# A change to a kernel

A Trainium2 kernel in Tile. Each change is traced through the code before it is run; then its result is given, and at the end why.

## The inputs

From the reference program:

~~~python
D_MODEL = 1024
BATCH = 1
SEQ = 1024
DEPTH = 1
RET_HEADS = 4
RET_DK = 256
RET_DV = 512
RET_CHUNK = 128
RET_QK_W = RET_HEADS * RET_DK
RET_V_W = RET_HEADS * RET_DV
ATT_GROUPS = ((128, 1), (512, 4), (2048, 16))
N_ATT_GROUPS = len(ATT_GROUPS)
ATT_HEADS_PER_GROUP = 4
ATT_HEAD_DIM = 128
ATT_GROUP_W = ATT_HEADS_PER_GROUP * ATT_HEAD_DIM
N_ATT_HEADS = N_ATT_GROUPS * ATT_HEADS_PER_GROUP
REL_BUCKETS = 32
REL_MAX_DIST = 2048
D_FF = 4 * D_MODEL
N_BRANCHES = 2
RMS_EPS = 1e-6
GN_EPS = 1e-5
ROPE_BASE = 10000.0
IN_SIZES = ([RET_QK_W, RET_QK_W, RET_V_W, RET_V_W]
            + [ATT_GROUP_W] * (3 * N_ATT_GROUPS)
            + [D_MODEL] * N_BRANCHES)
IN_COLS = sum(IN_SIZES)
IN_OFFSETS = [sum(IN_SIZES[:i + 1]) for i in range(len(IN_SIZES) - 1)]
kernel_name = "hybrid_retention_dilated_attn_block"
_drawn_inputs = setup_inputs
def setup_inputs(seed: int = 0) -> dict:
    key = jax.random.key(seed)
    ks = jax.random.split(key, 18)
    nrm = jax.random.normal
    f32 = jnp.float32
    return {
        "x": nrm(ks[0], (BATCH, SEQ, D_MODEL), f32),
        "c": nrm(ks[1], (BATCH, D_MODEL), f32),
        "w_ada": nrm(ks[2], (DEPTH, D_MODEL, 6 * D_MODEL), f32) * D_MODEL ** -0.5,
        "b_ada": nrm(ks[3], (DEPTH, 6 * D_MODEL), f32) * 0.02,
        "norm1_g": 1.0 + 0.02 * nrm(ks[4], (DEPTH, D_MODEL), f32),
        "w_in": nrm(ks[5], (DEPTH, D_MODEL, IN_COLS), f32) * D_MODEL ** -0.5,
        "rel_bias": nrm(ks[6], (REL_BUCKETS, N_ATT_HEADS), f32) * 0.5,
        "ret_gn_g": 1.0 + 0.02 * nrm(ks[7], (DEPTH, RET_V_W), f32),
        "ret_gn_b": 0.02 * nrm(ks[8], (DEPTH, RET_V_W), f32),
        "w_ret_out": nrm(ks[9], (DEPTH, RET_V_W, D_MODEL), f32) * RET_V_W ** -0.5,
        "w_att_out": nrm(ks[10], (DEPTH, ATT_GROUP_W, D_MODEL), f32) * ATT_GROUP_W ** -0.5,
        "w_o": nrm(ks[11], (DEPTH, D_MODEL, D_MODEL), f32) * D_MODEL ** -0.5,
        "norm2_g": 1.0 + 0.02 * nrm(ks[12], (DEPTH, D_MODEL), f32),
        "w_ff1": nrm(ks[13], (DEPTH, D_MODEL, D_FF), f32) * D_MODEL ** -0.5,
        "w_ff2": nrm(ks[14], (DEPTH, D_FF, D_MODEL), f32) * D_FF ** -0.5,
        "norm_f_g": 1.0 + 0.02 * nrm(ks[15], (D_MODEL,), f32),
    }
def setup_inputs(seed=0):
    import zlib
    import numpy as np
    out = dict(_drawn_inputs(seed))
    spreads = {}
    factors = {'norm1_g': 5.291,
     'ret_gn_g': 21.418,
     'ret_gn_b': 21.525,
     'norm2_g': 13.749,
     'norm_f_g': 21.063,
     'rel_bias': 14.762}
    for name, (base, spread) in spreads.items():
        noise = np.random.default_rng([zlib.crc32(name.encode()), seed]).standard_normal(out[name].shape)
        drawn = base * np.exp(spread * noise) if base else spread * noise
        out[name] = __import__('jax').numpy.asarray(drawn.astype(out[name].dtype))
    for name, factor in factors.items():
        out[name] = (out[name] * factor).astype(out[name].dtype)
    return out
~~~

## The kernel

This version passes the check below. Parts that the changes do not touch are left out, as marked.

~~~python
import itertools
import math
from contextlib import ExitStack
import numpy as np
import concourse.bass as bass
import concourse.tile as tile
from concourse import mybir
from concourse._compat import with_exitstack
F32 = mybir.dt.float32
F32R = mybir.dt.float32r
AF = mybir.ActivationFunctionType
ALU = mybir.AluOpType
AX = mybir.AxisListType
P = 128
D = 1024
S = 1024
NK = D // P
H = 4
C = 128
NC = S // C
# ... lines 21 to 61 left out
                raw = self.pool.tile([P, 1024], F32, tag="raw", name=f"raw{i}")
# ... lines 63 to 106 left out
def block_kernel(ctx, tc, io, stop=None, dbg=None):
# ... lines 108 to 113 left out
    wraw = ctx.enter_context(tc.tile_pool(name="wraw", bufs=3))
    whl = ctx.enter_context(tc.tile_pool(name="whl", bufs=3))
    PS = {}
    def banks(single):
# ... lines 118 to 121 left out
        PS["p"] = PS["ctx"].enter_context(tc.tile_pool(name=f"psum{PS['i']}", bufs=2, space=bass.MemoryType.PSUM,
                                                       reuse_waits="tile"))
        PS["n"] = 8 if single else 4
        PS["mm"], PS["first"] = 2, {}
    banks(True)
    def ps_mm(name):
        return PS["first"].pop("mm", None) or PS["p"].tile([P, 2, 512], F32, tag="mm", bufs=PS["mm"], name=name)
    def ps_s(name, shape=(P, 512)):
        return PS["first"].pop("s", None) or PS["p"].tile(list(shape), F32, tag="s", bufs=PS["n"], name=name)
    def ps_ac(name, j):
        tag = f"ac{j % 4}"
        return PS["first"].pop(tag, None) or PS["p"].tile([P, 512], F32, tag=tag, bufs=1, name=name)
    def banks_pv(order):
        banks(False)
        PS["n"], PS["mm"] = 2, 1
        for t in order:
            PS["first"][t] = ps_mm("mmf") if t == "mm" else ps_s("sf") if t == "s" else ps_ac(t + "f", int(t[2]))
    def banks_sc():
        banks(False)
        PS["first"]["s"] = ps_s("sf")
# ... lines 142 to 144 left out
    a1 = cst.tile([P, NK], F32, name="a1")
    a2 = cst.tile([P, NK], F32, name="a2")
    dsh = cst.tile([P, NK // 2], F32, name="dsh")
    pad = cst.tile([P, 2 * NK], F32, name="ng2")
    ng2 = pad[:, :NK]
# ... lines 150 to 163 left out
    def mm3(outs, w, xs, first, last, skip=False):
        wh, wl = w
        for o, (xh, xl) in zip(outs, xs):
            nc.tensor.matmul(o, wl, xh, start=first, stop=False, skip_group_check=skip)
# ... lines 168 to 176 left out
    class Blocks:
# ... lines 178 to 202 left out
        def flush(self):
            if self.low:
                _, _, t, src = self.low
                self.low = None
                nc.vector.tensor_sub(t[:, 512:], src, fv(t[:, :512]))
        def mm(self, q, n, ms=range(4)):
            if self.low and self.low[:2] == (q, n):
                self.flush()
            bank = BANK[n]
            ps = self.ps.setdefault(q, [None] * 4)
            if ps[bank] is None:
                ps[bank] = ps_s(f"{self.name}p{q}{bank}")
            t, kind = self.w[q, n]
            for m in ms:
                mm3([ps[bank]], (t[:, m * P:m * P + P], t[:, 512 + m * P:512 + m * P + P]), [self.x[OPERAND[n], m]],
                    m == 0 and n not in ("12", "s4", "22"), m == 3, True)
            if ms[-1] == 3 and self.kept(kind):
                self.slots.append(kind)
        def post(self, q, n):
            a, d, b, c = self.ps[q]
            if n == "11":
                self.t[q] = self.temps(f"{self.name}t{q}")
                nc.scalar.copy(self.t[q][0], a)
                return
            u, v = self.t[q]
            if n == "s1":
                nc.scalar.copy(v, d)
                self.held.add(q)
            elif n == "s2" and q in self.held:
                nc.vector.tensor_sub(u, u, b)
                nc.vector.tensor_add(v, v, u)
                self.out(q, "22", c, v)
            elif n == "s2":
                nc.vector.tensor_sub(u, u, b)
                nc.vector.tensor_sub(v, c, u)
                self.out(q, "22", v, d)
            elif n == "12":
                self.out(q, "11", a)
            elif n == "22":
                self.out(q, "21", c, u)
            elif n == "s4":
                self.out(q, "12", u, d)
        def run(self, items, sums, before=lambda q, n: None, after=lambda q, n: None, ahead=(), lazy=False):
            items_ahead = lambda i: i + 1 < len(items) and items[i + 1][1] in ahead
            for i, (q, n) in enumerate(items):
                before(q, n)
                self.mm(q, n)
                if n in ahead:
                    self.post(q, n)
                while sums and len(self.slots) > 1:
                    self.prep(sums.pop(0))
                if not items_ahead(i) and not (lazy and sums):
                    self.flush()
                if n not in ahead and n != "s1":
                    self.post(q, n)
                after(q, n)
    r0 = ExitStack()
    right0 = r0.enter_context(tc.tile_pool(name="right0", bufs=1, side="right"))
    cb = right0.tile([P, 1024], F32, name="cb")
    hpool_ctx = ExitStack()
    hpool = hpool_ctx.enter_context(tc.tile_pool(name="hpool", bufs=1))
    hh = [hpool.tile([P, S], F32R, name=f"hh{k}") for k in range(NK)]
    hl = [hpool.tile([P, S], F32R, name=f"hl{k}") for k in range(NK)]
    def halves(h, l):
        return [(h[:, :512], l[:, :512]), (h[:, 512:], l[:, 512:])]
    hx = [halves(hh[k], hl[k]) for k in range(NK)]
    decay = right0.tile([P, H * C], F32, name="decay")
    cs = right0.tile([P, 2, S], F32, name="cossin")
    x_ctx = ExitStack()
    xpool = x_ctx.enter_context(tc.tile_pool(name="xpool", bufs=1, reuse_waits="tile"))
    def x4(name, dt=F32):
        return xpool.tile([P, 1024], dt, tag="x", bufs=26, name=name)
    xt = [x4(f"xt{k}") for k in range(NK)]
    rb1 = x4("rb1")
    onehot = [x4("onehot0"), x4("onehot1")]
    rows = [x4("rows"), onehot[1][:, 384:]]
    brow_d = [dram.tile([12, 384], F32, name=f"browd{g}") for g in range(3)]
    bias_d = [[dram.tile([P, 384], F32, name=f"biasd{g}_{a}") for a in range(4)] for g in range(3)]
    early = {}
    def early_load(k):
# ... lines 283 to 289 stand in the diff
        for b in range(nb):
            nc.tensor.matmul(ss[:, b:b + 1], acc[:, b * P:(b + 1) * P], ones, start=True, stop=True)
        if meanwhile:
            meanwhile()
        return rstd_of(ss[:, :nb], name, pool)
    def rstd_of(ss, name, pool):
        nb = ss.shape[1]
        rs = pool.tile([P, 8], F32, tag="rs", bufs=2, name=name + "rs")
        nc.vector.tensor_scalar(rs[:, :nb], ss, 1.0 / D, RMS_EPS, op0=ALU.mult, op1=ALU.add)
        nc.gpsimd.tensor_tensor(rs[:, :nb], rs[:, :nb], mhalf[:, :nb], op=ALU.pow)
        return rs
    def rstd_bcast(rs, b0, nb, name):
        rb = ps_s(name + "rb")
        for b in range(nb):
            nc.tensor.matmul(rb[:, b * P:(b + 1) * P], rs[:, b0 + b:b0 + b + 1].to_broadcast([P, P]),
                             ident, start=True, stop=True)
        return rb[:, :nb * P]
# ... lines 307 to 313 stand in the diff
    def startup(issue, prepare, limits):
        limits = iter(limits)
        first["release"] = lambda: issue(next(limits))
        crow, orow = x4("crow")[:1], x4("orow")[:1, :P]
# ... lines 318 to 350 stand in the diff
        mod1(1, (SC1,))
        h1_low(0)
        first["lows"].pop(0)()
        mod1(1, (SH1,))
    def bias_rows(g):
        ps = ps_s(f"pb{g}")[:12, :384]
        nc.tensor.matmul(ps, rel[:33], bias_cut(onehot, g)[:33], start=True, stop=True)
        r = bias_cut(rows, g)[:12]
        nc.scalar.copy(r, ps)
    def bias_out(g):
        for a in range(4):
            src = brow_d[g][4 * g + a:4 * g + a + 1]
            nc.sync.dma_start(bias_d[g][a], src.to_broadcast([P, 384]))
    def mod1(k, parts=(SC1, SH1)):
        for i in parts:
            i += k
            t = early[i]
            nc.vector.scalar_tensor_tensor(t, t, 1.0, cb, op0=ALU.mult, op1=ALU.mult, accum_out=mods[:, i:i + 1])
    def mod_prep(i):
        def prep(raw):
            nc.vector.scalar_tensor_tensor(raw, raw, 1.0, cb, op0=ALU.mult, op1=ALU.mult,
                                           accum_out=mods[:, i:i + 1])
            nc.vector.tensor_add(mods[:, i:i + 1], mods[:, i:i + 1], vec[:, VC_BADA + i:VC_BADA + i + 1])
        return prep
    def mod_load(i):
        return io["w_ada"][i], mod_prep(i)
    def h1_mods(k):
        sh = mods[:, SH1 + k:SH1 + k + 1]
        nc.vector.tensor_add(sh, sh, vec[:, VC_BADA + SH1 + k:VC_BADA + SH1 + k + 1])
        nc.vector.scalar_tensor_tensor(a1[:, k:k + 1], mods[:, SC1 + k:SC1 + k + 1], bs1[:, k:k + 1],
                                       vec[:, VC_N1 + k:VC_N1 + k + 1], op0=ALU.add, op1=ALU.mult)
    def h1_scale(k, j=None):
        ts = slice(0, S) if j is None else slice(512 * j, 512 * j + 512)
        t = xt[k][:, ts]
        nc.vector.scalar_tensor_tensor(t, t, a1[:, k:k + 1], rb1 if j is None else first["rb"][j],
                                       op0=ALU.mult, op1=ALU.mult)
        nc.scalar.activation(hh[k][:, ts], t, AF.Identity, bias=mods[:, SH1 + k:SH1 + k + 1])
    def h1_low(k):
        nc.vector.scalar_tensor_tensor(hl[k], xt[k], mods[:, SH1 + k:SH1 + k + 1], fv(hh[k]),
                                       op0=ALU.add, op1=ALU.subtract)
    def proj_mm(ps, w, ks=range(NK), order=range(NK)):
        outs = ps if isinstance(ps, list) else [ps[:, 0, :], ps[:, 1, :]]
        for i in ks:
            mm3(outs, wk(w, order[i]), hx[order[i]], i == 0, i == NK - 1)
    def proj_gen(ps, w):
        for k in range(NK):
            proj_mm(ps, w, [k])
            yield
    def at(gen, n, call):
        for i, _ in enumerate(gen):
            if i == n:
                call()
            yield
    def drain(gen):
        for _ in gen:
            pass
    def weave(main, n, fill, m, lag=0, rest=True):
        done = 0
        for i, _ in enumerate(main):
            while i >= lag and done * (n - lag) < (i + 1 - lag) * m:
                next(fill, None)
                done += 1
        if rest:
            drain(fill)
    ret_ctx = ExitStack()
    R = {}
    def open_ret():
        x_ctx.close()
        R["p"] = ret_ctx.enter_context(tc.tile_pool(name="ret", bufs=1, reuse_waits="tile"))
        R["j"] = j_tile(2)
        for n in R_SMALL:
            R[n] = r_small(n, "00")
        R["state"] = R["p"].tile([P, 2, DV], F32, name="state")
        R["sh"] = R["p"].tile([P, 2, DV], F32R, name="stateh")
        R["sl"] = R["p"].tile([P, 2, DV], F32R, name="statel")
    R_SMALL = {"sm": ([P, C], F32, 1), "kh": ([P, 2, P], F32R, 1), "kl": ([P, 2, P], F32R, 1), "smh": ([P, C], F32R, 2),
               "sml": ([P, C], F32R, 2)}
    def r_small(n, name):
        if n in R:
            return R.pop(n)
        shape, dt, bufs = R_SMALL[n]
# ... lines 432 to 445 left out
    def copy_block():
        if copies:
            d, src, n, j = copies.pop(0)
            nc.sync.dma_start(d[n][j], io[src][WB[n], j])
            if n == "s3":
                quarter_sums(d, io[src], j)
# ... lines 452 to 474 left out
    NG = H * NC
    qk_d = [dram.tile([P, 4, S], F32, name=f"qkd{h}") for h in range(H)]
    v_d = [dram.tile([P, NC, 2, DV], F32, name=f"vd{h}") for h in range(H)]
    def fetch_qk(i):
        h, c = divmod(i, NC)
# ... lines 480 to 487 left out
    def fetch_v(i):
        h, c = divmod(i, NC)
# ... lines 490 to 508 left out
    def s_kt(i):
        p = R["p"]
        g = i
        h, c = divmod(g, NC)
        t = hd["j", g]
        ps = ps_s(f"sT{h}{c}")
# ... lines 515 to 519 left out
        pk = ps_s(f"kT{h}{c}", (P, 2, P)) if c < NC - 1 else None
# ... lines 521 to 524 left out
    def s_halves(g):
        h, c = divmod(g, NC)
# ... lines 527 to 542 left out
    def on_T(h, c):
        po = ps_s(f"oT{h}{c}", (P, 4, P))
        on = hd["o", h, c]
        if c == 0:
            hd["on", h] = [etile(f"on{h}{e}") for e in range(4)]
# ... lines 548 to 566 left out
    def norm_bias(g):
        h, c = divmod(g, NC)
# ... lines 569 to 572 left out
    def normed(g):
        h, c = divmod(g, NC)
        po, _, gr = hd["o", h, c]
        nb = hd.pop("nb")
        on = R["p"].tile([P, DV], F32, tag="on", bufs=2, name=f"onm{h}{c}")
        nc.scalar.activation(on, po, AF.Identity, scale=gr, bias=nb)
        hd["o", h, c] = on
    def silu(h, e):
        hd["srg", h, e] = etile(f"srg{h}{e}")
        nc.scalar.activation(hd["srg", h, e], flat(hd["rgp"]), AF.Silu)
    def chunk(h, c, ahead, w=None):
        p = R["p"]
        g = NC * h + c
# ... lines 586 to 589 left out
        if g == 2:
            first["release"]()
        if c == 7 and h in (1, 2):
            hd["sums"] = result_sums(slice(2 * h - 2, 2 * h))
# ... lines 594 to 621 left out
        if c < NC - 1:
# ... lines 623 to 629 left out
        elif c < NC - 1:
# ... lines 631 to 638 left out
        po = ps_s(f"o{h}{c}")
# ... lines 640 to 644 left out
        if c < NC - 1:
# ... lines 646 to 652 left out
        if g > 1:
            on_T(*divmod(g - 2, NC))
# ... lines 655 to 666 left out
        if c < NC - 1:
# ... lines 668 to 679 left out
    va_d = [dram.tile([S, 512], F32, name=f"vad{g}") for g in range(3)]
    aq_d = {(p, g, a): dram.tile([P, S], F32, name=f"aqd{p}{g}{a}") for p in range(2) for g in range(3) for a in range(2)}
    h12_d = [dram.tile([P, 2, 512], F32, name=f"h12d{m}") for m in range(4)]
    av = {}
    def av_k(g, k, w):
        ws = slice((k % 2) * 512, (k % 2) * 512 + 512)
        if k == 0:
            av[g] = [ps_s(f"av{g}{c}") for c in range(NC)]
# ... lines 688 to 693 left out
        for group in groups:
            for c in range(NC):
                for x, j in group:
                    nc.tensor.matmul(av[g][c], x[k][:, c * C:(c + 1) * C], w[j][:, ws], start=k == 0 and (x, j) == parts[0],
                                     stop=k == NK - 1 and (x, j) == parts[2], skip_group_check=True)
        for c in range(NC) if k == NK - 1 else ():
            if c % 2 == 0:
                t = x4(f"avo{g}{c}")
# ... lines 702 to 704 left out
    def split_first(raw):
# ... lines 706 to 708 left out
        first["lows"].append(lambda: nc.vector.tensor_sub(lo, raw, fv(hi)))
        return hi, lo
    split_first.weight = True
    def av_first(kk):
        def body(ahead, w):
            for k in (2 * kk, 2 * kk + 1):
                if k == 0:
                    for j, rb in enumerate(first["rb"]):
                        nc.scalar.copy(rb1[:, 512 * j:512 * j + 512], rb)
                if k % 2 == 0:
                    ahead(1)
                if k + 1 < NK:
                    h1_mods(k + 1)
                    h1_scale(k + 1)
                    if first["lows"]:
                        first["lows"].pop(0)()
                        h1_low(k + 1)
                        if k + 2 < NK:
                            mod1(k + 2)
                    elif k + 2 < NK:
# ... lines 729 to 736 left out
                if k == 3:
                    first["release"]()
# ... lines 739 to 750 left out
                if k == NK - 1:
# ... lines 752 to 754 left out
                    sh = mods[:, SH1:SH1 + NK].rearrange("p (m j) -> p m j", j=2)
# ... lines 756 to 763 left out
    def sums_of_h(name):
        low = None
        for m in range(4):
            k = 2 * m + 1
            e, o = xt[2 * m], xt[k]
# ... lines 769 to 782 left out
            if name != "t4":
                t = x4(f"xa{name}{m}", F32R)
# ... lines 785 to 792 left out
    ABW = io["w_av"]
    def avb_tile(n, part, name):
        if n in (2, 4, 6) or n > 11:
            return x4(name, F32R)
        return whl.tile([P, 1024], F32R, tag="w" + part, name=name)
    def avb_load(m):
        AB["w", m] = x4(f"abr{m}")
# ... lines 800 to 813 left out
    def avb_fetch(i, j):
        n = ABSEQ[i]
        raw = AB["w", i, j] = cs[:, j] if n == "s3" else x4(f"abr{n}{j}")
# ... lines 817 to 822 left out
        if j is not None and ABSEQ[m] in ("s1", "s2", "s4"):
# ... lines 824 to 827 left out
        nc.scalar.activation(hi, raw, AF.Copy, scale=sign)
# ... lines 829 to 833 left out
        if j is not None and ABSEQ[m] in ("s1", "s2"):
            avb_sum(j, {"s1": "s2", "s2": "s4"}[ABSEQ[m]])
    def avb_mm(i, m):
# ... lines 837 to 844 left out
        for p in range(4):
            if m == 0 and i > 0:
                avb_post(i - 1, p)
            if new and m == 0:
                AB["ps", bank, p] = ps_s(f"av{bank}{p}")
            xh, xl = (z[:, p * P:p * P + P] for z in XA[x, m])
            mm3([AB["ps", bank, p]], (xh, xl), [(wh, wl)], new and m == 0, m == 3, True)
    def avb_post(i, p):
        n = ABSEQ[i]
        ps = AB["ps", VPLAN[n][2], p]
        if n == "11":
            AB["r", p] = x4(f"abr{p}")
# ... lines 857 to 874 left out
    def av_blocks(ahead):
        def tables():
            nc.sync.dma_start(cs, io["cossin"])
            nc.sync.dma_start(decay, io["decay"])
# ... lines 879 to 909 left out
    def a_load(q, part):
        pair = PAIRS[q]
        src = io[{"g": "w_gate2", "a": "w_aq", "s": "w_rg2"}.get(pair[0]) or f"w_r{pair[1]}"]
        i = 2 * pair[1] + pair[2] if pair[0] == "a" else pair[-1]
        if q == 0 or q % 2 == 0 and part == 2:
            r = x4(f"wa{q}{part}")
        else:
            r = wraw.tile([P, 1024], F32, tag="raw", name=f"wa{q}{part}")
        nc.sync.dma_start(r, src[2 * i + part - 1])
        BA.raw[q, part] = r
    def a_place(kind, name):
        return x4(name, F32R) if kind == "x" else whl.tile([P, 1024], F32R, tag=kind, name=name)
    def a_two(name):
        t = x4(name)
# ... lines 924 to 927 left out
    def a_out(q, n, x, y=None):
        pair = PAIRS[q]
        if q not in OA:
            OA[q] = [x4(f"qa{q}{i}") for i in range(2)]
# ... lines 932 to 939 left out
        f = {"g": AF.Sigmoid, "s": AF.Silu}.get(pair[0], AF.Copy)
# ... lines 941 to 956 left out
    def rotate(q):
        _, t, h = PAIRS[q]
        u, v = BA.t[q]
        for hf in range(2):
            hs = slice(512 * hf, 512 * hf + 512)
# ... lines 962 to 969 left out
    srg_d = [[dram.tile([P, S], F32, name=f"srgd{h}{i}") for i in range(2)] for h in range(H)]
    gate_d = [dram.tile([P, S], F32, name=f"gated{i}") for i in range(16)]
    BA = Blocks("qa", XA, ["x"] * 4 + ["wh", "wl"] * 3, lambda kind: True, a_place, a_two, a_temps, a_out)
    def queries_keys(ahead):
# ... lines 974 to 979 left out
        def before(q, n):
            if n == ORDER[0] and q + 2 < NA:
                for part in (1, 2):
                    a_load(q + 2, part)
# ... lines 984 to 1015 left out
    def v_place(i, part, j):
        name = f"vw{part}{i}{j}"
        return whl.tile([P, 1024], F32R, tag="w" + part, name=name) if i % 3 == 1 and i < 13 else x4(name, F32R)
# ... lines 1019 to 1034 left out
    def v_mm(i, p):
# ... lines 1036 to 1038 left out
        if new:
            V["ps", bank, p] = ps_s(f"v{bank}{hp}{p}")
# ... lines 1041 to 1044 left out
    def v_post(i, p):
        hp, n = VSEQ[i]
        ps = V["ps", VPLAN[n][2], p]
        if n == "11":
            V["r", p] = x4(f"vr{hp}{p}", F32R)
# ... lines 1050 to 1057 left out
        if n != "s4" and i > len(VSEQ) - 4:
            t = x4(f"vo{i}{p}", F32R).rearrange("p (a b) -> p a b", a=2)
        elif n != "s4":
            t = wraw.tile([P, 2, DV], F32R, tag="raw", name=f"vo{i}{p}")
# ... lines 1062 to 1071 left out
    later_mods = [G1 + k for k in range(NK)] + [SH2 + k for k in range(NK)] + \
                 [SC2 + k for k in range(NK)] + [G2 + k for k in range(NK)]
    def later_mod(b, j):
        t = cs[:, b]
        nc.vector.scalar_tensor_tensor(t, t, 1.0, cb, op0=ALU.mult, op1=ALU.mult, accum_out=mods[:, j:j + 1])
        nc.vector.tensor_add(mods[:, j:j + 1], mods[:, j:j + 1], vec[:, VC_BADA + j:VC_BADA + j + 1])
    MODS = {"next": 0}
    def mod_fetch(i):
        if i < len(later_mods):
            nc.sync.dma_start(cs[:, i % 2], io["w_ada"][later_mods[i]])
# ... lines 1082 to 1086 left out
    def values(ahead):
        last = len(VSEQ) - 1
        for i, (hp, n) in enumerate(VSEQ):
            if i + 2 <= last:
                v_load(i + 2)
            for p in range(4):
# ... lines 1093 to 1108 left out
                if i == last - 2 and p == 3:
                    first["release"]()
# ... lines 1111 to 1125 left out
    for kk in range(4):
        steps.add(av_first(kk), [(io["w_av"][kk], split_first)], manual=True)
# ... lines 1128 to 1130 left out
    r_loads = {(0, 0): [io["w_rg"][0]], (H - 1, 7): [io["w_ak"][4]]}
    for t in range(1, 2 * H):
        r_loads[(t // 2, 2) if t % 2 else (t // 2 - 1, 7)] = [io["w_rg"][t]]
    for h in range(H):
        for c in range(NC):
# ... lines 1136 to 1139 left out
    A = {"later": []}
# ... lines 1141 to 1157 left out
    def tok(g, blk):
        return slice(128 * blk, 128 * blk + 128)
    def keys(g, blk):
        if g == 0 and blk > 0 or g == 1 and blk % 2 == 1:
            return slice(128 * (blk - 1), 128 * (blk + 1))
# ... lines 1163 to 1216 left out
    def scores_gen(pair, g, a):
# ... lines 1218 to 1221 left out
        for bank in SB[g]:
            ps = ps_s(f"sc{pair}{g}{a}{bank[0]}")
# ... lines 1224 to 1250 left out
    def scores_end(pair, g, a):
# ... lines 1252 to 1264 left out
        for blk in range(8):
            v = pslice(g, t, blk)[0]
            nc.scalar.activation(v, v, AF.Exp, bias=ng[:, blk:blk + 1], accum_out=st[:, g, blk, 2 + a:3 + a])
# ... lines 1268 to 1276 left out
    def v_fetch(pair, g):
        for j in range(2):
            if g == 0:
                A["v", g, j] = [A["r1"].tile([P, S], F32R, tag="att", bufs=8, name=f"vl{pair}{g}{j}")]
# ... lines 1281 to 1284 left out
    def vs_high(pair, g, j):
        if g == 0:
            hi = A["r1"].tile([P, S], F32R, tag="att", bufs=8, name=f"vh{pair}{g}{j}")
# ... lines 1288 to 1311 left out
    def stats_out(pair, g):
        if g == 1:
            A["stn"] = A["p"].tile([P, 3, 8, 4], F32, tag="stn", name=f"stn{pair}")
        d = dram.tile([S, 4], F32, name=f"std{pair}{g}")
# ... lines 1316 to 1320 left out
    def weights(pair):
# ... lines 1322 to 1343 left out
        ds = [dram.tile([S, 2], F32, name=f"wtd{pair}{g}") for g in (1, 2)]
# ... lines 1345 to 1363 left out
    def pv_tr(pair, g, a, bank):
        p, t = A["p"], A["P", g, a]
        pt = ps_s(f"pt{pair}{g}{a}{bank[0]}")
# ... lines 1367 to 1374 left out
    def pv_mm(pair, g, a, bank, pt, accs):
# ... lines 1376 to 1382 left out
        for i, q, k, n in runs:
            cs = slice(i * 128, (i + n) * 128)
            hf = q // 4
            first = hf not in accs
            if first:
# ... lines 1388 to 1390 left out
            nc.tensor.matmul(o, v[1], ph[:, cs], start=first, stop=False, skip_group_check=True)
            nc.tensor.matmul(o, v[0], pl[:, cs], start=False, stop=False, skip_group_check=True)
            nc.tensor.matmul(o, v[0], ph[:, cs], start=False, stop=True, skip_group_check=True)
    def pv_end(pair, g, a, acc, hf):
        sumt = A["P", 0, a][:, :1024]
        if g == 0:
            nc.scalar.copy(sumt[:, 512 * hf:512 * hf + 512], acc)
        else:
            n = 2 * g
            sv = sumt.rearrange("p (i r) -> p r i", r=2 * n)[:, n * hf:n * hf + n]
            nc.vector.tensor_add(sv, acc.rearrange("p (r i) -> p r i", r=n), sv)
        if g == 2 and hf == 1:
            h = 2 * pair + a
            ah = A["r1"].tile([P, S], F32R, tag="att", bufs=8, name=f"ah{h}")
            al = A["r1"].tile([P, S], F32R, tag="att", bufs=8, name=f"al{h}")
# ... lines 1406 to 1430 left out
    def weave_pv(main, n, pair, parts, ahead, last=None):
        first = A.get(("at", pair), 0)
        if first == 0:
# ... lines 1434 to 1437 left out
        A["at", pair] = first + parts
        lead = 2 if first == 0 else 1
        done = 0
        for y in range(parts):
# ... lines 1442 to 1445 left out
            for call in calls.get(first + y, ()):
                call()
        drain(main)
        if first + parts == NPV:
# ... lines 1450 to 1466 left out
    def att_step(pair, i):
        g, a = combos[i]
        def body(*args):
# ... lines 1470 to 1473 left out
            if i > 0:
                last = combos[i - 1]
                weave(gen, NK, scores_gen(pair, *last), len(SB[last[0]]), lag=2)
            elif pair == 0:
# ... lines 1478 to 1480 left out
                on_T(H - 1, NC - 2)
                on_T(H - 1, NC - 1)
                drain(gen)
                u_final(H - 1)
                for add in result_sums(slice(4, 8)):
# ... lines 1486 to 1488 left out
            else:
                weave_pv(gen, NK, 0, 10, args[0], lambda: k_split(pair, g, a, ps))
# ... lines 1491 to 1503 left out
    def cover_step(pair, n):
        i = COVER[pair][n]
        def body(*args):
# ... lines 1507 to 1529 left out
            else:
                weave_pv(gen, NK, pair, 20 if pair else (16, 14)[n - 2], args[0])
                t = A["r1"].tile([P, S], F32, tag="att", bufs=8, name=f"g0{i}s")
# ... lines 1533 to 1535 left out
    for pair in range(2):
        for i, (g, a) in enumerate(combos):
            steps.add(att_step(pair, i),
                      ([] if i == pair == 0 else [wsplit(io["w_ak"][g * 4 + 2 * pair + a])]) +
                      ([(aq_d[pair, *combos[i - 1]], q_prep(pair, *combos[i - 1]))] if i > 0 else []),
                      manual=i == 0)
        for n in range(len(COVER[pair])):
            more = [(aq_d[pair, *combos[-1]], q_prep(pair, *combos[-1]))] if n == 0 else []
            steps.add(cover_step(pair, n), more + [wsplit(io["w_gate"][len(COVER[0]) * pair + n])], manual=n > 0)
# ... lines 1545 to 1547 left out
    def gate_step(ahead, w):
        ps = ps_mm("gate9")
        weave_pv(proj_gen(ps, w), NK, 1, 20, ahead)
# ... lines 1551 to 1553 left out
        t = G["p"].tile([P, S], F32, tag="g1", bufs=8, name="g11")
# ... lines 1555 to 1559 left out
    def gate_load(b, j):
        G[b, j] = G["p"].tile([P, S], F32, tag=f"g{b}", bufs=8, name=f"g{b}{j}")
        nc.sync.dma_start(G[b, j], gate_d[8 * b + j])
    steps.add(gate_step, [wsplit(io["w_gate"][len(COVER[0] + COVER[1])])], manual=True)
    def open_mh():
        hpool_ctx.close()
        G["mh"] = mh_ctx.enter_context(tc.tile_pool(name="mh", bufs=1, reuse_waits="tile"))
        nc.vector.scalar_tensor_tensor(a2, mods[:, SC2:SC2 + NK], 1.0, vec[:, VC_N2:VC_N2 + NK],
                                       op0=ALU.add, op1=ALU.mult)
        G["mp"] = mh_ctx.enter_context(tc.tile_pool(name="mp", bufs=1, reuse_waits="tile"))
        sh = mods[:, SH2:SH2 + NK].rearrange("p (m j) -> p m j", j=2)
# ... lines 1571 to 1638 left out
    def r_place(i, part, s):
        name = f"rw{part}{i}{s}"
        if i == 0:
            return G["p"].tile([P, 1024], F32R, tag="g0", bufs=8, name=name)
        if i % 3 == 1:
            return whl.tile([P, 1024], F32R, tag="w" + part, name=name)
# ... lines 1645 to 1650 left out
    def r_mm(i, p):
# ... lines 1652 to 1654 left out
        if new and bank != "c":
            Q["ps", bank, p] = ps_s(f"ro{bank}{p}")
        hi, lo = Q["w", i, p // 2]
        for m in range(4):
            k = slice(512 * (p % 2) + m * P, 512 * (p % 2) + m * P + P)
            mm3([Q["ps", bank, p]], (hi[:, k], lo[:, k]), [Q["x", i, m]], new and m == 0, m == 3, True)
    def r_post(n, p):
        ps = Q["ps", RPLAN[n][2], p]
        if n == "11":
            Q["r", 2 * p] = G["p"].tile([P, S], F32, tag="g0", bufs=8, name=f"ret{2 * p}")
        if n == "s1":
            Q["r", 2 * p + 1] = G["p"].tile([P, S], F32, tag="g0", bufs=8, name=f"ret{2 * p + 1}")
# ... lines 1667 to 1683 left out
    def r_final(blk, p):
        i, hf = 2 * p + int(blk[0]) - 1, int(blk[1]) - 1
        hs = slice(512 * hf, 512 * hf + 512)
# ... lines 1687 to 1694 left out
    def r_split(blk, p):
        i, hf = 2 * p + int(blk[0]) - 1, int(blk[1]) - 1
        m = G[1, i][:, 512 * hf:512 * hf + 512]
        if blk == "21":
            t = A["r1"].tile([P, S], F32R, tag="att", bufs=8, name=f"m{i}{hf}")
# ... lines 1700 to 1706 left out
    def ret_out(ahead):
        banks(True)
        for p in range(4):
            Q["ps", "c", p] = ps_s(f"roc{p}")
# ... lines 1711 to 1746 left out
    for j in range(4):
        steps.add(att_out_step(j), [wsplit(io["w_att_out"][j])])
    steps.add(ret_out, manual=True)
    def x1_load(f, src=None):
        t = G["p"].tile([P, S], F32, tag="g0", bufs=8, name=f"x1{'r' if src else ''}_{f}")
        nc.sync.dma_start(t, (src or io["xT"])[f])
        G["x1", f] = t
    def norm_acc(x, f, key, pool):
        n = x.shape[1]
        if f == 0:
            acc = pool.tile([P, 512], F32, tag="nacc", bufs=2, name=f"acc{key}")[:, :n]
            nc.scalar.activation(acc, x, AF.Square)
            G["acc", key] = acc
        else:
            sq = pool.tile([P, 512], F32, tag="nsq", bufs=2, name=f"sq{key}{f}")[:, :n]
            nc.scalar.activation(sq, x, AF.Square)
            (nc.vector if f == 7 else nc.gpsimd).tensor_add(G["acc", key], G["acc", key], sq)
    def wo_step(hf, f):
        def body(w):
# ... lines 1766 to 1774 left out
            hs = slice(512 * hf, 512 * hf + 512)
            ps = ps_s(f"wo{hf}{f}")
# ... lines 1777 to 1779 left out
            if hf == 1 and f == 0:
                G["rs"] = rstd_rows(G["acc", "n20"], "n20", G["mp"])
            if hf == 1 and f == 1:
                G["rb"] = rstd_bcast(G["rs"], 0, 4, "n20")
# ... lines 1784 to 1790 left out
    x1_d = [dram.tile([P, S], F32, name=f"x1d{f}") for f in range(8)]
# ... lines 1792 to 1795 left out
    def h2_first(ks):
# ... lines 1797 to 1799 left out
        for k in ks:
            t = G["x1", k][:, :512]
            nc.vector.scalar_tensor_tensor(t, t, a2[:, k:k + 1], G["rb"], op0=ALU.mult, op1=ALU.mult)
# ... lines 1803 to 1808 left out
        if ks[-1] == NK - 1:
            low()
    for hf in range(2):
        for f in range(8):
            steps.add(wo_step(hf, f), [wsplit(io["w_o"][f])])
# ... lines 1814 to 1817 left out
    a_d = {t: dram.tile([P, S], F32, name=f"ad{t}") for t in range(8 * NS, 2 * NQ)}
    xs_d = [dram.tile([P, 7, 4, 512], F32, name=f"xsd{c}") for c in range(NS)]
    def w1_load(q, part):
        if q < 2:
            t = G["p"].tile([P, 1024], F32, tag="g1", bufs=8, name=f"w1r{q}{part}")
        elif q < 3:
            t = wraw.tile([P, 1024], F32, tag="raw", name=f"w1r{q}{part}")
        else:
            t = G["p"].tile([P, 1024], F32, tag="g0", bufs=8, name=f"w1r{q}{part}")
        nc.sync.dma_start(t, io["w_ff1"][2 * q + part - 1])
        BF.raw[q, part] = t
# ... lines 1829 to 1839 left out
    def f_out(q, n, x, y=None):
        if ("out", q) not in M:
            M["out", q] = [G["p"].tile([P, S], F32, tag="g0", bufs=8, name=f"a{2 * q + i}") for i in range(2)]
# ... lines 1843 to 1849 left out
        nc.scalar.activation(o, o, AF.Square)
# ... lines 1851 to 1859 left out
    def a_sums(q, part):
        e, o = M["out", q]
        r = A["r1"].tile([P, 2, 512], F32, tag="att", bufs=8, name=f"as{q}{part}")
        if part == 0:
# ... lines 1864 to 1871 left out
        nc.sync.dma_start(xs_d[c][:, 3 + 2 * part:5 + 2 * part, m], r)
    BF = Blocks("f", X, ["g1"] * 4 + ["att*"] * 4 + ["att"] * 2 + ["att*"] * 2 + ["wh", "wl"] * 3,
                lambda kind: kind in ("att", "wh", "wl"), f_place, f_sums, f_temps, f_out)
    def x_split(name, m, src, pool, tag, bufs, k=None):
# ... lines 1876 to 1887 left out
    def ff1(ahead):
        def t_(k, half):
            return G["x1", k][:, 512 * half:512 * half + 512]
        def norm(k):
            t = t_(k, 1)
            nc.vector.scalar_tensor_tensor(t, t, a2[:, k:k + 1], G["rb"], op0=ALU.mult, op1=ALU.mult)
        BF.mm(0, "11", range(3))
        G["rs"] = rstd_rows(G["acc", "n21"], "n21", G["mp"], lambda: BF.prep((2, "11"), (2, "s1")))
# ... lines 1896 to 1898 left out
        G["rb"] = rstd_bcast(G["rs"], 0, 4, "n21")
# ... lines 1900 to 1964 left out
        for k in range(NK):
            del G["x1", k]
        for part in (1, 2):
            w1_load(3, part)
        sums = [(q, n) for q in range(2, NQ) for n in ORDER]
        items = sums[:4] + [(0, "22"), (1, "22")] + sums[4:]
        def before(q, n):
            if (q, n) == (2, "22"):
                for part in (1, 2):
                    w1_load(4, part)
            if q > 2 and n == ORDER[0] and q + 2 < NQ:
                for part in (1, 2):
                    w1_load(q + 2, part)
# ... lines 1978 to 1980 left out
        late = {(q + 1, n): (q, part) for q in range(Q0, Q0 + 4 * NS) for part, n in enumerate(("11", "s1"))}
# ... lines 1982 to 2001 left out
    def b_tiles(name):
        return (G["p"].tile([P, S], F32R, tag="g1", bufs=8, name=name + "h"),
                A["r1"].tile([P, S], F32R, tag="att", bufs=8, name=name + "l"))
    def b_raw(c, b, s):
# ... lines 2006 to 2008 left out
        nc.sync.dma_start(t, io["w_ff2s"][(4 * c + ("11", "12", "21", "22").index(b)) * 2 + s])
# ... lines 2010 to 2018 left out
    def b_load(i):
        for j in range(2):
# ... lines 2021 to 2025 left out
            lo = A["r1"].tile([P, S], F32R, tag="att", bufs=8, name=f"b{i}{j}l")
            nc.sync.dma_start(fv(lo), src)
            B["x", i, j] = lo
    def b_x(i, j):
        lo = B["x", i, j]
        hi = G["p"].tile([P, S], F32R, tag="g1", bufs=8, name=f"b{i}{j}h")
# ... lines 2032 to 2053 left out
    def b_mm(i, p):
        c, n = SEQ[i]
        bank = PLAN[n][1]
        if n in ("11", "s1", "12"):
            B["ps", bank, p] = ps_s(f"f2{bank}{i}{p}")
# ... lines 2059 to 2068 left out
    def second_ahead(n):
        if n == "11":
            nc.vector.tensor_scalar_mul(ng2, mods[:, G2:G2 + NK], -1.0)
# ... lines 2072 to 2090 left out
    def ff2_blocks(ahead):
        for i, (c, n) in enumerate(SEQ):
# ... lines 2093 to 2101 left out
            if i == len(SEQ) - 2:
                first["release"]()
# ... lines 2104 to 2124 left out
    def ff2(c, j):
        def body(w):
            xs = [halves(*M["a", 4 * c + k]) for k in range(4)]
            for f in range(2):
                i = 2 * j + f
                ps = [ps_s(f"f2{c}{i}{hf}") for hf in range(2)]
# ... lines 2131 to 2146 left out
    def ff2_last(r, j):
        t0, n = RUNS[r]
        hs = slice(t0, t0 + n)
        def body():
            for i in (2 * j, 2 * j + 1):
                ps = ps_s(f"f2l{r}{i}")[:, :n]
# ... lines 2153 to 2175 left out
    def fin_rows(r):
        G["rs", r] = rstd_rows(G["acc", f"nf{r}"], f"nf{r}", G["mp"])
    def fin_bcast(r):
        G["rb", r] = rstd_bcast(G["rs", r], 0, RUNS[r][1] // P, f"nf{r}")
    def fin_out(r, tiles):
        t0, n = RUNS[r]
        hs = slice(t0, t0 + n)
        for i in tiles:
# ... lines 2184 to 2186 left out
            nc.vector.scalar_tensor_tensor(o[:, i % 2, :], G["x1", i][:, hs], vec[:, VC_NF + i:VC_NF + i + 1],
                                           G["rb", r], op0=ALU.mult, op1=ALU.mult)
            if i % 2 == 1:
                nc.sync.dma_start(io["out"][i - 1:i + 1].rearrange("f p t -> p f t")[:, :, hs], o)
# ... lines 2191 to 2201 left out
    for c in range(2 * NS, 7):
        for j in range(4):
            steps.add(ff2(c, j), [wsplit(io["w_ff2"][4 * (c - 2 * NS) + j])] + behind)
            behind = [(a_d[4 * c + 4 + j], a_prep(4 * c + 4 + j))]
    for r in range(3):
        for j in range(4):
            steps.add(ff2_last(r, j), behind + [(io["w_ff2"][28 - 8 * NS + j], last_prep(j))] if r == 0 else [])
            behind = []
    steps.run(startup)
    mh_ctx.close()
    gate_ctx.close()
    right_ctx.close()
    PS["ctx"].close()
def _cols(w):
    k, n = w.shape
    return np.ascontiguousarray(w.reshape(k // P, P, n // P, P).transpose(2, 1, 0, 3)).reshape(n // P, P, -1)
def _pairs(w):
    k, n = w.shape
    t = w.reshape(k // 256, 2, P, n // 256, 2, P).transpose(3, 4, 2, 1, 0, 5)
    return np.ascontiguousarray(t).reshape(n // P, P, -1)
def _k4(w):
    k = w.shape[0]
    t = w.reshape(k // 512, 4, P, 4, 2, P).transpose(0, 3, 2, 4, 1, 5)
    return np.ascontiguousarray(t).reshape(k // 512 * 4, P, 1024)
def _quads(w):
    k = w.shape[0]
    t = w.reshape(k // 1024, 4, 2, P, 2, 2, 2, P).transpose(0, 6, 2, 4, 3, 5, 1, 7)
    return np.ascontiguousarray(t).reshape(-1, P, 1024)
def _blocks(w):
    t = _quads(w).reshape(2, 4, 2, P, 1024).transpose(1, 3, 0, 2, 4)
    return np.ascontiguousarray(t.reshape(4, P, 4, 1024).transpose(0, 2, 1, 3))
def _vblocks(w):
    t = w.reshape(4, 2, P, 2, 2, 512).transpose(4, 1, 2, 3, 0, 5)
    return np.ascontiguousarray(t.reshape(4, P, 4, 1024).transpose(0, 2, 1, 3))
def _vcols(w, width):
    n = w.shape[1] // width
    kk = 1024 // width
    t = w.reshape(NK // kk, kk, P, n, width).transpose(3, 0, 2, 1, 4)
    return np.ascontiguousarray(t).reshape(n * (NK // kk), P, 1024)
def _vec(v):
    return np.asarray(v).reshape(-1, P).T
def _constants():
    f = np.float32
    half = 128
    inv = (f(10000.0) ** (-np.arange(half, dtype=f) / f(half))).astype(f)
    ang = inv[:, None] * np.arange(S, dtype=f)[None, :]
    cossin = np.stack([np.cos(ang), np.sin(ang)], axis=1).astype(f)
    cst = np.zeros((P, CS_W), f)
    decay = np.zeros((P, H * C), f)
    cst[:, CS_ID:CS_ID + P] = np.eye(P, dtype=f)
    i = np.arange(C, dtype=np.float64)
    for h in range(H):
        lg = math.log(GAMMA[h])
        decay[:, h * C:(h + 1) * C] = \
            np.where(i[None, :] >= i[:, None], np.exp(-lg * (i[:, None] + 1)), 0.0) / 16.0
        cst[:, CS_KDEC + h] = np.exp(lg * (C - 1 - i)) / 16.0
        cst[:, CS_EPS + h] = GN_EPS * np.exp(-2 * lg * (i + 1))
    cst[:, CS_ONE] = 1.0
    cst[:, CS_MH:CS_MH + 8] = -0.5
    def bucket(d):
        large = 16 + (np.log(np.maximum(d, 1).astype(f) / f(16)) / f(math.log(2048 / 16)) * f(16)).astype(np.int32)
        return np.where(d < 16, d, np.minimum(large, 31))
    onehot = np.zeros((33, 3, 384), f)
    y = np.arange(384)
    m = 255 - y
    for g, (win, dil) in enumerate(GROUPS):
        if g < 2:
            ok, dist = (m >= 0) & (m <= 128), np.clip(m, 0, 128) * dil
        else:
            ok, dist = (m >= 0) & (m <= 127) & (m % 2 == 0), np.clip(m, 0, 127) // 2 * dil
        onehot[bucket(dist), g, y] = 1.0
        onehot[32, g, ~ok] = NEG
    return {"cossin": cossin, "cst": cst, "decay": decay, "onehot": onehot.reshape(33, -1)}
def pack(x, c, w_ada, b_ada, norm1_g, w_in, rel_bias, ret_gn_g, ret_gn_b,
         w_ret_out, w_att_out, w_o, norm2_g, w_ff1, w_ff2, norm_f_g):
    A = np.asarray
    w = A(w_in)[0]
    att = w[:, 6144:10752].reshape(1024, 3, 3, 512)
    rg = w[:, 4096:6144].reshape(1024, 4, 512)
    gates = lambda js: np.concatenate([w[:, 10752 + P * j:10752 + P * j + P] for j in js], axis=1)
# ... lines 2282 to 2288 stand in the diff
             _vec(A(ret_gn_g)[0]), _vec(A(ret_gn_b)[0])], axis=1)),
        "rel_bias": A(rel_bias),
        "w_rq": _pairs(w[:, 0:1024]),
        "w_rk": _pairs(w[:, 1024:2048]),
        "w_rv": _vblocks(w[:, 2048:4096]),
        "w_rg": _cols(rg[:, :, :256].reshape(1024, 1024)),
        "w_rg2": _pairs(rg[:, :, 256:].reshape(1024, 1024)),
        "w_aq": _pairs(att[:, :, 0].reshape(1024, 1536)),
        "w_ak": _cols(att[:, :, 1].reshape(1024, 1536)),
        "w_av": _vcols(att[:, :, 2].reshape(1024, 1536), 512),
        "w_gate": _cols(gates(i for c in COVER for i in c)),
        "w_gate2": _pairs(gates(GATES)),
        "w_ret_out": _blocks(A(w_ret_out)[0]),
        "w_att_out": _k4(A(w_att_out)[0]),
        "w_o": _cols(A(w_o)[0]),
        "w_ff1": _pairs(A(w_ff1)[0]),
        "w_ff2": _k4(np.concatenate([A(w_ff2)[0, :512], A(w_ff2)[0, 3584:]])),
        "w_ff2s": _quads(A(w_ff2)[0, 512:3584]),
    }
    a.update(_constants())
    return a
def kernel(**inputs):
    import concourse.bacc as _bacc
    from concourse.bass_utils import run_bass_kernel_spmd as _run
    packed = pack(**inputs)
    nc = _bacc.Bacc("TRN2", target_bir_lowering=False, num_devices=1, dynamic_dma_scratch_size=1024)
    arrays, io = {}, {}
    for name, a in packed.items():
        arrays[f"in_{name}_dram"] = a
        io[name] = nc.dram_tensor(f"in_{name}_dram", a.shape, mybir.dt.from_np(a.dtype), kind="ExternalInput").ap()
    io["out"] = nc.dram_tensor("out_0_dram", (NK, P, S), F32, kind="ExternalOutput").ap()
    with tile.TileContext(nc) as tc:
        block_kernel(tc, io)
    r = _run(nc, [arrays], core_ids=[0])
    out = r.results[0]["out_0_dram"].reshape(D, S)
    return np.ascontiguousarray(out.T).reshape(1, S, D)
~~~

## The check

Each version is built for the chip and then run in the instruction-level simulator with its race detector on. The run must end, and the outputs must be finite and agree with the reference within bounds. A version can fail by a data race, a semaphore race, a deadlock, NaN or inf, wrong values, a read of memory that it has not written, or a refusal by the build. The simulator fills memory that was never written with NaN and refuses most reads of bytes that still belong to an earlier tile. Tile gives a tile its slot at its first write; tiles of one tag take their slots in the order in which the code first writes them, while other ready work may be reordered; a deadlock over slots is found when the kernel is built. The race detector takes semaphore waits and drains, with what follows from them, as order. Queue order serves between TensorE's matmuls and transposes, except in the row-tile case below; on another engine it does not order a compute instruction's write after an earlier compute instruction's read, whatever the distance. It also counts as data races, when nothing orders them, two engines on one PSUM bank and 32-partition quadrant, reads included; two matmuls from different row tiles of one tiling mode into one bank and quadrant; and two Pool instructions in which different Q7 cores both read or both write the same 16 partitions, the cores being counted from each operand's start partition. A wait on an engine's compute instruction covers its earlier compute instructions. Most reads of SBUF or PSUM bytes last written under another tensor's name are refused, padding included.

## Change 1, to the kernel above

~~~diff
--- before.py
+++ after.py
@@ -283,7 +283,6 @@
         for i in (SC1 + k, SH1 + k):
             early[i] = x4(f"em{i}")
             nc.sync.dma_start(early[i], io["w_ada"][i])
-        nc.sync.dma_start(xt[k], io["xT"][k])
     def rstd_rows(acc, name, pool, meanwhile=None):
         nb = acc.shape[1] // P
         ss = ps_s(name + "ss")
@@ -307,7 +306,6 @@
     bs1 = xpool.tile([P, NK], F32, name="bs1")
     rel = xpool.tile([P, 12], F32, name="rel")
     dsh1 = xpool.tile([P, NK // 2], F32, name="dsh1")
-    ss1 = xpool.tile([P, NK], F32, name="ss1")
     first = {"lows": []}
     def bias_cut(t, g):
         return t[0][:, 384 * g:384 * g + 384] if g < 2 else t[1][:, :384]
@@ -318,33 +316,42 @@
         nc.vector.memset(rel[32:33], 1.0)
         nc.vector.memset(orow, 1.0)
         nc.sync.dma_start(crow, io["c"])
-        xn = [x4(f"xn{b}") for b in range(NC)]
-        for b in range(NC):
-            nc.sync.dma_start(xn[b], io["x"][b])
-            if b == 1:
+        acc, sqs = x4("acc1"), [x4("sq0"), x4("sq1")]
+        for k in range(NK):
+            nc.sync.dma_start(xt[k], io["xT"][k])
+            if k == 4:
                 nc.sync.dma_start(rel[:32], io["rel_bias"])
                 for g in range(3):
                     nc.sync.dma_start(bias_cut(onehot, g)[:33], io["onehot"][:, 384 * g:384 * g + 384])
-            if b == 4:
+            if k == 6:
                 nc.sync.dma_start(ct, io["cst"])
                 nc.sync.dma_start(vec, io["vec"])
+        for j in range(2):
+            pc = ps_s(f"pc{j}")
+            nc.tensor.matmul(pc, orow, crow[:, j * 512:(j + 1) * 512], start=True, stop=True)
+            first["pc", j] = pc
+        nc.scalar.activation(acc, xt[0], AF.Square)
+        for k in range(1, NK):
+            sq = sqs[k % 2]
+            cut = 512 if k == NK - 1 else S
+            for a in range(0, S, cut):
+                part = slice(a, a + cut)
+                nc.scalar.activation(sq[:, part], xt[k][:, part], AF.Square)
+                nc.vector.tensor_add(acc[:, part], acc[:, part], sq[:, part])
+            if k in (2, 3):
+                nc.scalar.activation(cb[:, (k - 2) * 512:(k - 1) * 512], first["pc", k - 2], AF.Silu)
         for k in range(NK):
             early_load(k)
             if k in (0, 1, 3):
                 issue((k + 3) // 2)
-        for j in range(2):
-            pc = ps_s(f"pc{j}")
-            nc.tensor.matmul(pc, orow, crow[:, j * 512:(j + 1) * 512], start=True, stop=True)
-            nc.scalar.activation(cb[:, j * 512:(j + 1) * 512], pc, AF.Silu)
-        for b in range(NC):
-            nc.scalar.activation(xn[b], xn[b], AF.Square, accum_out=ss1[:, b:b + 1])
-        for g in range(3):
+        for g in range(2):
             bias_rows(g)
-        rs = rstd_of(ss1, "n1", xpool)
+        rs = [rstd_rows(acc[:, 512 * j:512 * j + 512], f"n1{j}", xpool) for j in range(2)]
+        bias_rows(2)
         mod1(0)
         nc.vector.tensor_scalar_add(bs1, vec[:, VC_BADA + SC1:VC_BADA + SC1 + NK], 1.0)
         h1_mods(0)
-        first["rb"] = [rstd_bcast(rs, 4 * j, 4, f"n1{j}") for j in range(2)]
+        first["rb"] = [rstd_bcast(rs[j], 0, 4, f"n1{j}") for j in range(2)]
         prepare(1)
         for j in range(2):
             h1_scale(0, j)
@@ -2282,7 +2289,6 @@
     a = {
         "xT": np.ascontiguousarray(A(x)[0].T).reshape(NK, P, S),
         "c": A(c).reshape(1, D),
-        "x": A(x)[0].reshape(NC, P, D),
         "w_ada": np.ascontiguousarray(A(w_ada)[0].T).reshape(48, P, D),
         "vec": np.ascontiguousarray(np.concatenate(
             [_vec(A(norm1_g)[0]), _vec(A(norm2_g)[0]), _vec(A(norm_f_g)), _vec(A(b_ada)[0]),
~~~

### Trace

1. The hunks in order.
- Hunk 1: `early_load` loses the DMA into `xt[k]`.
- Hunk 2: the tile `ss1` is dropped from `xpool`.
- Hunk 3a: eight `xn` tiles (tag "x") go; `acc1`, `sq0`, `sq1` (tag "x") come; the `xt[k]` loads move to the front; `rel`/`onehot` load at k=4, `ct`/`vec` at k=6.
- Hunk 3b: the `pc0`, `pc1` matmuls (PSUM tag "s") move ahead of `early_load`; squares are summed into `acc`; the Silu into `cb` sits at k=2,3.
- Hunk 3c: `bias_rows(2)` moves behind two `rstd_rows` calls (tags "s" and "rs"); `rstd_bcast` takes `rs[j]`.
- Hunk 4: input "x" leaves `pack`.

2. Is `xt` written before its readers? `nc.sync.dma_start(xt[k], io["xT"][k])` runs for k=0..7 before `nc.scalar.activation(acc, xt[0], AF.Square)`. Each load covers [128, 1024]. The later in-place write in `h1_scale` follows the Square reads in code order, and Tile tracks that write-after-read on the tile. No printed line still reads `io["x"]`, `xn` or `ss1`.

3. The accumulation loop by hand.
- Before the loop: `acc` = xt[0]², all 1024 columns.
- k=1: `sq = sqs[1]`, cut=1024, one part 0:1024. ScalarE writes `sq1`, VectorE adds it into `acc`.
- k=2: `sqs[0]`, first write of `sq0`; then `cb[:, 0:512]` from `pc0`.
- k=3: `sqs[1]` is rewritten after the add of k=1 read it; then `cb[:, 512:1024]` from `pc1`.
- k=7: `sqs[1]`, cut=512, parts 0:512 and 512:1024; both halves are squared and added.

Every `sq` part is written just before its add, so nothing unwritten is read. `cb` is whole before `mod1(0)` reads it. The ScalarE rewrite of a `sq` after a VectorE read is a dependency on one tile, for which Tile emits the semaphore; the file uses no critical section in the printed lines. Both inputs of `tensor_add` are SBUF from partition 0, so the quadrant hazard of two SBUF inputs cannot arise.

4. Does the sum equal the old `ss1`? `xT` is `A(x)[0].T.reshape(NK, P, S)`, so `xt[k][p, s]` = x[s, 128k+p], and `acc[p, s]` sums the squares over k. In `rstd_rows`, `nb = 512 // 128 = 4`, and `matmul(ss[:, b:b + 1], acc[:, b * P:(b + 1) * P], ones, ...)` contracts over p: `ss[m, b]` is the sum over 1024 features for token 512j+128b+m. The old `ss1[m, 4j+b]` held the same token. `rstd_of` scales by `1.0 / D` and fills `rs[:, :4]`. `rstd_bcast(rs[j], 0, 4, ...)` reads columns 0..3, exactly those written. Operands are fp32 SBUF, [128,128] by [128,1]. `ones` is defined in left-out lines; `CS_ONE` is a column of `cst`, and the `ct` load at k=6 precedes the call.

5. Can the four column matmuls spoil each other? Each has `start=True, stop=True` in one bank. The Trainium skill, "PSUM — Partial Sum Buffer", states that the first-matmul flag clears the written-bits of the bank and not the data. Nothing accumulates, so columns 0..3 keep their values, and `tensor_scalar` reads only `ss[:, :nb]`.

6. PSUM tag "s", eight slots under `banks(True)`. First writes in order: `pc0`, `pc1`, `pb0`, `pb1`, `n10ss`, `n11ss`, `pb2`, `n10rb` fill slots 1 to 8; `n11rb` is ninth and needs a freed slot. `pc0` is released by the Silu at k=2, which reads only what its matmul wrote. Then `av[g]` takes eight banks at k=0; the two `rb` tiles are released by `h1_scale(0, j)` and by the copies into `rb1` at the head of `av_first`, which need no `av` tile. All other seven are consumed inside `startup`. Each tile has its own bank and `pc` has a single reader, so no bank is shared by two engines.

7. Tag "rs", `bufs=2`. Two tiles are now live together, `n10rs` and `n11rs`, until their `rstd_bcast`. Two slots hold two tiles, with no third request in `xpool` among the printed lines. The two GpSimd `pow` instructions write different tiles and both read `mhalf[:, :4]` from partition 0; both operands start at partition 0, so each core takes the same 16 partitions in both instructions.

8. Tag "x", `bufs=26`: can the slots deadlock? First writes in order: `orow`, `crow`, `xt0`..`xt4`, `onehot0`, `onehot1`, `xt5`..`xt7` (12), `acc1`, `sq1`, `sq0` (15), then early tiles in pairs: k=0..4 give 25, `em(SC1+5)` is 26. `em(SH1+5)` is the 27th and waits for a release.
- `crow` and `orow` free after the `pc` matmuls, and `sq0`, `sq1` after k=6,7; none of these needs a later tile. Four slots cover the 27th to 30th tile.
- The 31st, `em(SH1+7)`, takes the slot of `acc1`, released by the `rstd_rows` matmuls, which read no early tile and no `rows`.
- `rows`, 32nd, is first written by `nc.scalar.copy(r, ps)` in `bias_rows(0)` and waits behind those. It needs a sixth release. `onehot0` cannot serve until `pb0` and `pb1` have run; those matmuls need only `rel`, `onehot` and PSUM, so `onehot0` frees without `rows`. `mod1(0)` also frees two early tiles.
- `rb1`, 33rd, takes one of the slots from `mod1`.

Is there a queue cycle? On TensorE `pb0`, `pb1` and the `ss` matmuls wait on no ScalarE copy, since free banks exist. ScalarE's squares all precede the `rows` copy. VectorE's adds precede `mod1`. The sync queue may stall at an early load until `acc1` frees, with all loads that `acc1` needs issued earlier. The old version first wrote 2+8+2+24 tiles here, five more than now. Whether `issue` allocates tag "x" tiles lies in left-out lines; the printed `split_first` loads point to `wraw`/`whl`.

9. `bias_rows(2)` moved. It reads `onehot[1][:33, :384]`, loaded at k=4, and writes `onehot[1][:12, 384:768]`, disjoint columns. `rel[32:33]` is set by the memset, `rel[:32]` by DMA. Only `rstd_rows` newly stands before it on TensorE, with no shared tile.

10. Space and engines. `xpool` shrinks by `ss1`; both "rs" slots were already declared. Square and Silu run on ScalarE with legal SBUF and PSUM operands; interleaving them can at most cost table loads.

11. Weighing. Values match token for token (step 4), no unwritten byte is read, and PSUM needs nine tiles against eight slots with an early release. The riskiest new access is the 32nd "x" tile, `rows`, behind early loads that wait on `acc1`; the matmuls over `acc[:, b * P:(b + 1) * P]` and over `bias_cut(onehot, g)[:33]` free slots without depending on it. The remaining doubt is the schedule that the builder picks around the unseen `issue`. The version is expected to pass.

Verdict before the run: it passes the check (chance of passing: 88 in 100).

### Result

The version passed the check.

## Why change 1 passed

A near version deadlocked:

~~~text
DeadlockException: Deadlock detected!
Tile raw3_544 (needed by I-545, InstDMACopy from kernel.py::64) is waiting for a slot of tag 'raw' of pool 'wraw' (bufs=3); all of that tag's slots are held by raw0_294, raw1_300, raw2_310.
Tile sq1_275 (needed by I-333, InstActivation from kernel.py::343) is waiting for a slot of tag 'x' of pool 'xpool' (bufs=26); all of that tag's slots are held by acc1_273, em0_292, em10_302, em11_306, em12_312, em13_316, em14_320, em15_324, em1_298, em2_304, em3_308, em4_314, em5_318, em6_322, em7_326, em8_290, em9_296, onehot1_117, xt0_107, xt1_108, xt2_109, xt3_110, xt4_111, xt5_112, xt6_113, xt7_114.
[cut]
~~~

From that version to this one:

~~~diff
--- before.py
+++ after.py
@@ -327,8 +327,4 @@
                 nc.sync.dma_start(ct, io["cst"])
                 nc.sync.dma_start(vec, io["vec"])
-        for k in range(NK):
-            early_load(k)
-            if k in (0, 1, 3):
-                issue((k + 3) // 2)
         for j in range(2):
             pc = ps_s(f"pc{j}")
@@ -345,4 +341,8 @@
             if k in (2, 3):
                 nc.scalar.activation(cb[:, (k - 2) * 512:(k - 1) * 512], first["pc", k - 2], AF.Silu)
+        for k in range(NK):
+            early_load(k)
+            if k in (0, 1, 3):
+                issue((k + 3) // 2)
         for g in range(2):
             bias_rows(g)
~~~

The tightest place is tag "x" with `bufs=26`. The deciding rule comes from the check's statement, and the message bears it out: a tile gets its slot at its first write, and tiles of one tag are first written in code order.

Here `for k in range(NK): early_load(k)` stands after the loop of squares. `orow`, `crow`, eight `xt` and two `onehot` make 12 tiles; `acc1`, `sq1`, `sq0` are 13th to 15th, so the sum never waits for a slot. The sixteen `em` tiles are 16th to 31st. The five beyond 26 can take the slots of `crow`, `orow`, `onehot0`, `sq0`, `sq1`, whose last readers use no `em` tile.

The near version has that loop ahead of the squares (both hunks). The `em` tiles become 13th to 28th, `acc1` 29th, `sq1` 30th, which needs four releases. Three came: `crow`, `orow` and `onehot0` are absent from the holders, which count 16 + 8 + `acc1_273` + `onehot1_117` = 26. `acc1` cannot free without `sq1_275`. The `em` tiles wait for `mod1`, which reads `cb`. The cut message does not show why `mod1(0)` freed nothing; likely the Silu and `mod1` stood behind the blocked Square and add. The wait of `raw3_544` is likely a consequence. The chip: not run.

The trace in hindsight. Step 8 decided it; its counts (15, 25, 31, 32; 36 against 31) recount correctly. Step 11 ranked `rows` riskiest, while the near run points at `sq1` and the place of `early_load`.

Step 6 is false in "no bank is shared by two engines": each `rb` bank is read by VectorE in `h1_scale(0, j)` and by ScalarE in the copy to `rb1`. The earlier kernel has the same pair; Tile's ordering of two engines on one tile's bank protects it.

Steps 4 (`ones`) and 8 (`issue`) rested on left-out lines; the pass shows that neither hid a fault, and the near run's holders of tag "x" include no tile of `issue`. That `em(SH1+7)` takes the slot of `acc1` was a guess: `onehot0` can serve.

To carry over. When a change adds scratch tiles to a tag that prefetch loads nearly fill, number the tag's tiles by first write against `bufs`. For each tile past the limit, find a release that depends neither on that tile nor on a later one.
